# Second block: low-part weight splits of the state-space loop moved to GpSimd, and earlier starts for the output and merge products

A Trainium2 kernel in raw Bass, reviewed for correctness before it was run.

## The reference

~~~python
import jax, jax.numpy as jnp
from jax import lax
import numpy as np
import math
D_MODEL = 1024
BATCH = 1
SEQ = 512
DEPTH = 1
HEAD_DIM = 64
D_MIX = D_MODEL
D_CONV = D_MIX // 2
D_ATTN = D_MIX - D_CONV
N_HEADS = D_ATTN // HEAD_DIM
CONV_WIDTH = 3
DILATED_BRANCHES = ((128, 1), (512, 4), (2048, 16))
BLOCK = 128
D_FF = ((-(-8 * D_MODEL // 3) + 255) // 256) * 256
D_IN = 3 * D_CONV + 3 * D_ATTN
EPS = 1e-6
def rms_norm(x, g):
    xf = x.astype(jnp.float32)
    y = xf * lax.rsqrt(jnp.mean(xf * xf, axis=-1, keepdims=True) + EPS)
    return (y * g.astype(jnp.float32)).astype(x.dtype)
def short_conv(u, w):
    return lax.conv_general_dilated(
        u, w[:, None, :].astype(u.dtype), window_strides=(1,),
        padding=[(CONV_WIDTH - 1, 0)], dimension_numbers=("NWC", "WIO", "NWC"),
        feature_group_count=u.shape[-1])
def dilated_branch(q, k, v, window, dil):
    B, S, H, dh = q.shape
    M = S // dil
    L = window // dil
    nb = -(-M // BLOCK)
    Mp = nb * BLOCK
    pad = Mp - M
    def to_sub(t):
        return t.reshape(B, M, dil, H, dh).transpose(0, 2, 1, 3, 4).reshape(B * dil, M, H, dh)
    qs, ks, vs = to_sub(q), to_sub(k), to_sub(v)
    Bd = B * dil
    qb = jnp.pad(qs, ((0, 0), (0, pad), (0, 0), (0, 0))).reshape(Bd, nb, BLOCK, H, dh)
    def band(t):
        tp = jnp.pad(t, ((0, 0), (BLOCK, pad), (0, 0), (0, 0)))
        prev = tp[:, :Mp].reshape(Bd, nb, BLOCK, H, dh)
        cur = tp[:, BLOCK:].reshape(Bd, nb, BLOCK, H, dh)
        return jnp.concatenate([prev, cur], axis=2)
    kw, vw = band(ks), band(vs)
    s = jnp.einsum("bnqhd,bnkhd->bnhqk", qb, kw, preferred_element_type=jnp.float32)
    i = jnp.arange(BLOCK)[:, None]
    j = jnp.arange(2 * BLOCK)[None, :]
    dist = BLOCK + i - j
    kpos = (jnp.arange(nb)[:, None, None] - 1) * BLOCK + j[None]
    valid = ((dist >= 0) & (dist <= L))[None] & (kpos >= 0)
    s = jnp.where(valid[None, :, None], s, -jnp.inf)
    m = jnp.max(s, axis=-1, keepdims=True)
    e = jnp.exp(s - m)
    den = jnp.sum(e, axis=-1, keepdims=True)
    p = e / den
    lse = (m + jnp.log(den))[..., 0]
    o = jnp.einsum("bnhqk,bnkhd->bnqhd", p.astype(vw.dtype), vw)
    o = o.reshape(Bd, Mp, H, dh)[:, :M]
    lse = lse.transpose(0, 1, 3, 2).reshape(Bd, Mp, H)[:, :M]
    o = o.reshape(B, dil, M, H, dh).transpose(0, 2, 1, 3, 4).reshape(B, S, H, dh)
    lse = lse.reshape(B, dil, M, H).transpose(0, 2, 1, 3).reshape(B, S, H)
    return o, lse
def dilated_mixture(q, k, v):
    outs, lses = [], []
    for window, dil in DILATED_BRANCHES:
        o, lse = dilated_branch(q, k, v, window, dil)
        outs.append(o)
        lses.append(lse)
    w = jax.nn.softmax(jnp.stack(lses, axis=0), axis=0)
    o = jnp.sum(w[..., None] * jnp.stack(outs, axis=0).astype(jnp.float32), axis=0)
    return o.astype(q.dtype)
def first_inputs(seed: int = 0) -> dict:
    key = jax.random.key(seed)
    ks = jax.random.split(key, 13)
    f32 = jnp.float32
    def gain(k_, n):
        return 1.0 + 0.05 * jax.random.normal(k_, (DEPTH, n), f32)
    return {
        "x": jax.random.normal(ks[0], (BATCH, SEQ, D_MODEL), f32),
        "g_mix": gain(ks[1], D_MODEL),
        "w_in": jax.random.normal(ks[2], (DEPTH, D_MODEL, D_IN), f32) * D_MODEL ** -0.5,
        "conv_w": jax.random.normal(ks[3], (DEPTH, CONV_WIDTH, D_CONV), f32) * CONV_WIDTH ** -0.5,
        "g_q": gain(ks[4], HEAD_DIM),
        "g_k": gain(ks[5], HEAD_DIM),
        "g_conv_out": gain(ks[6], D_CONV),
        "g_attn_out": gain(ks[7], D_ATTN),
        "w_out": jax.random.normal(ks[8], (DEPTH, D_MIX, D_MODEL), f32) * D_MIX ** -0.5,
        "g_ffn": gain(ks[9], D_MODEL),
        "w_gate": jax.random.normal(ks[10], (DEPTH, D_MODEL, D_FF), f32) * D_MODEL ** -0.5,
        "w_up": jax.random.normal(ks[11], (DEPTH, D_MODEL, D_FF), f32) * D_MODEL ** -0.5,
        "w_down": jax.random.normal(ks[12], (DEPTH, D_FF, D_MODEL), f32) * D_FF ** -0.5,
    }
def first_block(x, g_mix, w_in, conv_w, g_q, g_k, g_conv_out, g_attn_out, w_out,
              g_ffn, w_gate, w_up, w_down):
    B, S, _ = x.shape
    splits = [D_CONV, 2 * D_CONV, 3 * D_CONV, 3 * D_CONV + D_ATTN, 3 * D_CONV + 2 * D_ATTN]
    for l in range(DEPTH):
        h = rms_norm(x, g_mix[l])
        z = h @ w_in[l]
        u, gb, gc, q, k, v = jnp.split(z, splits, axis=-1)
        y_conv = gb * short_conv(gc * u, conv_w[l])
        q = rms_norm(q.reshape(B, S, N_HEADS, HEAD_DIM), g_q[l]) * (HEAD_DIM ** -0.5)
        k = rms_norm(k.reshape(B, S, N_HEADS, HEAD_DIM), g_k[l])
        v = v.reshape(B, S, N_HEADS, HEAD_DIM)
        y_attn = dilated_mixture(q, k, v).reshape(B, S, D_ATTN)
        mix = jnp.concatenate([rms_norm(y_conv, g_conv_out[l]),
                               rms_norm(y_attn, g_attn_out[l])], axis=-1)
        x = x + mix @ w_out[l]
        h = rms_norm(x, g_ffn[l])
        x = x + (jax.nn.silu(h @ w_gate[l]) * (h @ w_up[l])) @ w_down[l]
    return x
SSM_WIDTH = D_MODEL // 2
SSM_GROUP = 16
SSM_GROUPS = SSM_WIDTH // SSM_GROUP
SSM_STATE = 64
SSM_CHUNK_MAX = 512
DT_MIN = 1e-3
DT_MAX = 1e-1
ATTN_HEADS = 8
ATTN_WIDTH = ATTN_HEADS * HEAD_DIM
IDX_HEADS = 8
IDX_DIM = 64
IDX_SCALE = (IDX_HEADS * IDX_DIM) ** -0.5
TOPK_MAX = 256
Q_BLOCK = 128
RMS_EPS = 1e-6
IN_WIDTHS = (
    SSM_WIDTH,
    SSM_WIDTH,
    ATTN_WIDTH,
    HEAD_DIM,
    HEAD_DIM,
    ATTN_WIDTH,
    IDX_HEADS * IDX_DIM,
    IDX_DIM,
    IDX_HEADS,
    D_MODEL,
    D_MODEL,
)
IN_COLS = sum(IN_WIDTHS)
IN_SPLITS = tuple(int(s) for s in np.cumsum(IN_WIDTHS)[:-1])
def rms_norm_2(x, g):
    x32 = x.astype(jnp.float32)
    y = x32 * lax.rsqrt(jnp.mean(x32 * x32, axis=-1, keepdims=True) + RMS_EPS)
    return (y * g.astype(jnp.float32)).astype(x.dtype)
def _complex_affine_combine(e1, e2):
    a1r, a1i, b1r, b1i = e1
    a2r, a2i, b2r, b2i = e2
    return (a1r * a2r - a1i * a2i,
            a1r * a2i + a1i * a2r,
            a2r * b1r - a2i * b1i + b2r,
            a2r * b1i + a2i * b1r + b2i)
def s5_mixer(u, a_re, a_im, b_re, b_im, c_re, c_im, d_skip, log_dt):
    bsz, seq_len, _ = u.shape
    f32 = jnp.float32
    ar, ai = a_re.astype(f32), a_im.astype(f32)
    dt = jnp.exp(log_dt.astype(f32))[:, None]
    mag = jnp.exp(ar * dt)
    abar_r, abar_i = mag * jnp.cos(ai * dt), mag * jnp.sin(ai * dt)
    den = ar * ar + ai * ai
    nr = abar_r - 1.0
    cr = (nr * ar + abar_i * ai) / den
    ci = (abar_i * ar - nr * ai) / den
    br, bi = b_re.astype(f32), b_im.astype(f32)
    bb_r = cr[..., None] * br - ci[..., None] * bi
    bb_i = cr[..., None] * bi + ci[..., None] * br
    cre, cim = c_re.astype(f32), c_im.astype(f32)
    chunk = math.gcd(seq_len, SSM_CHUNK_MAX)
    n_chunks = seq_len // chunk
    ug = u.astype(f32).reshape(bsz, n_chunks, chunk, SSM_GROUPS, SSM_GROUP)
    ug = ug.transpose(1, 0, 2, 3, 4)
    def chunk_step(h0, u_c):
        h0r, h0i = h0
        bu_r = jnp.einsum('btgp,gnp->btgn', u_c, bb_r)
        bu_i = jnp.einsum('btgp,gnp->btgn', u_c, bb_i)
        a_r = jnp.broadcast_to(abar_r, bu_r.shape)
        a_i = jnp.broadcast_to(abar_i, bu_i.shape)
        cum_r, cum_i, hl_r, hl_i = lax.associative_scan(
            _complex_affine_combine, (a_r, a_i, bu_r, bu_i), axis=1)
        h_r = hl_r + cum_r * h0r[:, None] - cum_i * h0i[:, None]
        h_i = hl_i + cum_r * h0i[:, None] + cum_i * h0r[:, None]
        y = (jnp.einsum('btgn,gpn->btgp', h_r, cre)
             - jnp.einsum('btgn,gpn->btgp', h_i, cim))
        return (h_r[:, -1], h_i[:, -1]), y
    h_init = (jnp.zeros((bsz, SSM_GROUPS, SSM_STATE), f32),
              jnp.zeros((bsz, SSM_GROUPS, SSM_STATE), f32))
    _, y = lax.scan(chunk_step, h_init, ug)
    y = y.transpose(1, 0, 2, 3, 4).reshape(bsz, seq_len, SSM_WIDTH)
    y = y + d_skip.astype(f32) * u.astype(f32)
    return y.astype(u.dtype)
def dsa_mixer(q, k, v, q_idx, k_idx, w_idx):
    bsz, seq_len = q.shape[0], q.shape[1]
    f32 = jnp.float32
    top_k = min(TOPK_MAX, seq_len // 4)
    n_blocks = seq_len // Q_BLOCK
    key_pos = jnp.arange(seq_len)
    k_idx32 = k_idx.astype(f32)
    attn_scale = HEAD_DIM ** -0.5
    def to_blocks(t):
        return t.reshape((bsz, n_blocks, Q_BLOCK) + t.shape[2:]).swapaxes(0, 1)
    def block(args):
        blk, qb, qib, wb = args
        q_pos = blk * Q_BLOCK + jnp.arange(Q_BLOCK)
        causal = key_pos[None, :] <= q_pos[:, None]
        s = jax.nn.relu(jnp.einsum('bqhd,bkd->bqhk', qib.astype(f32), k_idx32)) * IDX_SCALE
        score = jnp.einsum('bqh,bqhk->bqk', wb.astype(f32), s)
        score = jnp.where(causal[None], score, -jnp.inf)
        _, sel = lax.top_k(score, top_k)
        valid = sel <= q_pos[None, :, None]
        k_sel = jax.vmap(lambda kk, ii: kk[ii])(k, sel)
        v_sel = jax.vmap(lambda vv, ii: vv[ii])(v, sel)
        logits = jnp.einsum('bqhd,bqkd->bqhk', qb.astype(f32), k_sel.astype(f32)) * attn_scale
        logits = jnp.where(valid[:, :, None, :], logits, -jnp.inf)
        p = jax.nn.softmax(logits, axis=-1)
        o = jnp.einsum('bqhk,bqkd->bqhd', p, v_sel.astype(f32))
        return o.astype(qb.dtype)
    out = lax.map(block, (jnp.arange(n_blocks), to_blocks(q), to_blocks(q_idx), to_blocks(w_idx)))
    return out.swapaxes(0, 1).reshape(bsz, seq_len, ATTN_WIDTH)
def hybrid_layer(x, c, norm_g, w_mod, b_mod, w_in, a_re, a_im, b_re, b_im, c_re, c_im,
                 d_skip, log_dt, w_glu, b_glu, w_a_o, w_b_o, w_out):
    bsz, seq_len, _ = x.shape
    mod = jax.nn.silu(c) @ w_mod + b_mod
    shift, scale, gate = jnp.split(mod, 3, axis=-1)
    h = rms_norm_2(x, norm_g) * (1 + scale[:, None]) + shift[:, None]
    proj = h @ w_in
    xa, za, q, k, v, zb, qi, ki, wi, ga, gb = jnp.split(proj, IN_SPLITS, axis=-1)
    ya = jax.nn.gelu(s5_mixer(xa, a_re, a_im, b_re, b_im, c_re, c_im, d_skip, log_dt))
    g = ya @ w_glu + b_glu
    ya = g[..., :SSM_WIDTH] * jax.nn.sigmoid(g[..., SSM_WIDTH:])
    ya = (ya * jax.nn.silu(za)) @ w_a_o
    yb = dsa_mixer(q.reshape(bsz, seq_len, ATTN_HEADS, HEAD_DIM), k, v,
                   qi.reshape(bsz, seq_len, IDX_HEADS, IDX_DIM), ki, wi)
    yb = (yb * jax.nn.silu(zb)) @ w_b_o
    merged = jax.nn.sigmoid(ga) * ya + jax.nn.sigmoid(gb) * yb
    return x + gate[:, None] * (merged @ w_out)
def second_inputs(seed: int = 0) -> dict:
    key = jax.random.key(seed)
    ks = jax.random.split(key, 20)
    f32 = jnp.float32
    G, N, P = SSM_GROUPS, SSM_STATE, SSM_GROUP
    def nrm(k, shape, std):
        return jax.random.normal(k, shape, f32) * std
    n_idx = jnp.arange(N, dtype=f32)
    return {
        "x": nrm(ks[0], (BATCH, SEQ, D_MODEL), 1.0),
        "c": nrm(ks[1], (BATCH, D_MODEL), 1.0),
        "norm_g": 1.0 + nrm(ks[2], (DEPTH, D_MODEL), 0.02),
        "w_mod": nrm(ks[3], (DEPTH, D_MODEL, 3 * D_MODEL), 0.5 * D_MODEL ** -0.5),
        "b_mod": nrm(ks[4], (DEPTH, 3 * D_MODEL), 0.01),
        "w_in": nrm(ks[5], (DEPTH, D_MODEL, IN_COLS), D_MODEL ** -0.5),
        "a_re": -0.5 + nrm(ks[6], (DEPTH, G, N), 0.01),
        "a_im": math.pi * n_idx + nrm(ks[7], (DEPTH, G, N), 0.01),
        "b_re": nrm(ks[8], (DEPTH, G, N, P), (2 * P) ** -0.5),
        "b_im": nrm(ks[9], (DEPTH, G, N, P), (2 * P) ** -0.5),
        "c_re": nrm(ks[10], (DEPTH, G, P, N), N ** -0.5),
        "c_im": nrm(ks[11], (DEPTH, G, P, N), N ** -0.5),
        "d_skip": nrm(ks[12], (DEPTH, SSM_WIDTH), 1.0),
        "log_dt": jax.random.uniform(ks[13], (DEPTH, G), f32,
                                     minval=math.log(DT_MIN), maxval=math.log(DT_MAX)),
        "w_glu": nrm(ks[14], (DEPTH, SSM_WIDTH, 2 * SSM_WIDTH), SSM_WIDTH ** -0.5),
        "b_glu": nrm(ks[15], (DEPTH, 2 * SSM_WIDTH), 0.01),
        "w_a_o": nrm(ks[16], (DEPTH, SSM_WIDTH, D_MODEL), SSM_WIDTH ** -0.5),
        "w_b_o": nrm(ks[17], (DEPTH, ATTN_WIDTH, D_MODEL), ATTN_WIDTH ** -0.5),
        "w_out": nrm(ks[18], (DEPTH, D_MODEL, D_MODEL), D_MODEL ** -0.5),
        "final_g": 1.0 + nrm(ks[19], (D_MODEL,), 0.02),
    }
def second_block(x, c, norm_g, w_mod, b_mod, w_in, a_re, a_im, b_re, b_im, c_re, c_im,
              d_skip, log_dt, w_glu, b_glu, w_a_o, w_b_o, w_out, final_g):
    for l in range(DEPTH):
        x = hybrid_layer(x, c, norm_g[l], w_mod[l], b_mod[l], w_in[l], a_re[l], a_im[l],
                         b_re[l], b_im[l], c_re[l], c_im[l], d_skip[l], log_dt[l],
                         w_glu[l], b_glu[l], w_a_o[l], w_b_o[l], w_out[l])
    return rms_norm_2(x, final_g)
def setup_inputs(seed=0):
    out = dict(first_inputs(seed))
    for name, value in second_inputs(seed + 1).items():
        if name != "x":
            out[name + "_2"] = value
    return out
def reference(
    x, g_mix, w_in, conv_w, g_q, g_k, g_conv_out, g_attn_out, w_out, g_ffn, w_gate, w_up,
    w_down, c_2, norm_g_2, w_mod_2, b_mod_2, w_in_2, a_re_2, a_im_2, b_re_2, b_im_2, c_re_2,
    c_im_2, d_skip_2, log_dt_2, w_glu_2, b_glu_2, w_a_o_2, w_b_o_2, w_out_2, final_g_2,
):
    x = first_block(
        x, g_mix, w_in, conv_w, g_q, g_k, g_conv_out, g_attn_out, w_out, g_ffn, w_gate, w_up,
        w_down,
    )
    return second_block(
        x, c_2, norm_g_2, w_mod_2, b_mod_2, w_in_2, a_re_2, a_im_2, b_re_2, b_im_2, c_re_2,
        c_im_2, d_skip_2, log_dt_2, w_glu_2, b_glu_2, w_a_o_2, w_b_o_2, w_out_2, final_g_2,
    )
_drawn_inputs = setup_inputs
def setup_inputs(seed=0):
    import zlib
    import numpy as np
    out = dict(_drawn_inputs(seed))
    spreads = {}
    factors = {'norm_g_2': 8.0,
     'b_mod_2': 8.0,
     'a_re_2': 64.0,
     'a_im_2': 64.0,
     'b_re_2': 64.0,
     'b_im_2': 64.0,
     'c_re_2': 64.0,
     'c_im_2': 64.0,
     'log_dt_2': 64.0,
     'b_glu_2': 57.596}
    for name, (base, spread) in spreads.items():
        noise = np.random.default_rng([zlib.crc32(name.encode()), seed]).standard_normal(out[name].shape)
        drawn = base * np.exp(spread * noise) if base else spread * noise
        out[name] = __import__('jax').numpy.asarray(drawn.astype(out[name].dtype))
    for name, factor in factors.items():
        out[name] = (out[name] * factor).astype(out[name].dtype)
    return out
~~~

## The kernel before

This version passed the check below.

Parts that the change does not touch are left out, as marked.

~~~python
import concourse.bass as bass
from concourse import mybir
from contextlib import ExitStack
import numpy as np
F32 = mybir.dt.float32
F32R = mybir.dt.float32r
I32 = mybir.dt.int32
ALU = mybir.AluOpType
ACT = mybir.ActivationFunctionType
AX = mybir.AxisListType
P = 128
S = 512
TB = S // P
D = 1024
KD = D // P
HALF = D // 2
KH = HALF // P
HD = 64
NPAIR = 4
FF = ((-(-8 * D // 3) + 255) // 256) * 256
KF = FF // P
EPS = 1e-6
NEG = -1e30
GONE = -3e38
TOPK = min(256, S // 4)
ROUNDS = TOPK // 8
IDX_SCALE = float((8 * 64) ** -0.5)
G2, NST, GP = 32, 64, 16
NCH = G2 * NST // P
LEVELS = 9
MIX_STEPS, S5_STEPS = 9, 32
Z_U, Z_GB, Z_GC, Z_Q, Z_K, Z_V = (j * HALF for j in range(6))
Y_XA, Y_ZA, Y_Q, Y_K, Y_ZB, Y_QI, Y_KI, Y_WI = 0, 512, 1024, 1536, 1664, 2176, 2688, 2752
Y_GA, Y_GB = 2760, 3784
NKI = Y_GA - Y_KI
N_MIX = 0
N_WO = N_MIX + 24
N_FF = N_WO + KD
N_DN = N_FF + 2 * KF
N_KV = N_DN + KF
N_IX = N_KV + 2
N_S5 = N_IX + 2 * NPAIR
N_AT = N_S5 + 24
N_AB = N_AT + 8
N_O2 = N_AB + 8
N_END = N_O2 + KD
CB = [0, 128, 384, 768, 1280]
OFF = [0, 512, 896, 1152, 1280]
V_GMIX, V_CONV, V_GCONV, V_GATT, V_GFFN, V_C, V_NG, V_BMOD, V_BGLU, V_DSK, V_FG, V_GQ, V_GK = \
    0, 8, 20, 24, 28, 36, 44, 52, 76, 84, 88, 96, 97
NV1 = 98
W_ARE, W_AIM, W_LDT = 0, 16, 32
# ... lines 53 to 63 left out
def gfree_count(n):
    return n // 2 - (KF // 2 if n >= N_KV else 0)
class Steps:
    def __init__(self, eng, sem):
        self.eng, self.sem, self.base, self.k, self.i, self.per = eng, sem, 0, 0, None, 0
    def mark(self, ins):
        ins.then_inc(self.sem, 1)
        self.k += 1
        return self.k
    def need(self, k=None):
        k = self.k if k is None else k
        self.eng.wait_ge(self.sem, self.base + k if self.i is None else self.i * self.per + (self.base + k))
    def enter(self, i, per):
        self.base, self.k, self.i, self.per = self.base + self.k, 0, i, per
# ... lines 78 to 80 left out
def program(nc, io):
# ... lines 82 to 84 left out
    out = io[-1]
    e_dram = nc.dram_tensor("rotations", [NCH, P, 2, S], F32, kind="Internal").ap()
    with ExitStack() as ctx:
        base = (nc.sbuf_base + 63) // 64 * 64
        top = [base]
        def at(name, shape, dt=F32, off=None):
            size = 4 * int(np.prod(shape[1:]))
            if off is None:
                off = top[0]
                top[0] += (size + 31) // 32 * 32
            return nc.alloc_sbuf_tensor_at(name, shape, dt, offset=off)
        def sem(name):
            return ctx.enter_context(nc.semaphore(name))
        PB = [ctx.enter_context(nc.psum_tensor(f"bank{b}", [P, S], F32)) for b in range(8)]
        SB, TBANK, OB = (PB[4], PB[5], PB[6], PB[2]), (PB[6], PB[2], PB[4], PB[5]), PB[7]
        xT = at("xT", [P, KD, S])
        hH, hL = at("hH", [P, KD, S], F32R), at("hL", [P, KD, S], F32R)
        raw = [at(f"raw{s}", [P, 1024]) for s in range(2)]
        wH = [at(f"wH{s}", [P, 1024], F32R) for s in range(2)]
        wL = [at(f"wL{s}", [P, 1024], F32R) for s in range(2)]
        cst = at("cst", [P, C_M1])
        vec, svec = at("vec", [P, NV1]), at("svec", [P, NV2])
        ones = at("ones", [P, P])
        epst = at("epst", [P, 1])
        csil, mod, gs = at("csil", [P, KD]), at("mod", [P, 3 * KD]), at("gs", [P, KD])
        mx, nmx, rs, rinv = (at(n, [P, 8]) for n in ("mx", "nmx", "rs", "rinv"))
        sm = at("sm", [P, 24])
        sp = at("sp", [P, 20, NCH])
        spi = at("spi", [P, NCH], I32)
        hbg, ldt = at("hbg", [P, KH]), at("ldt", [P, 2])
        m8 = at("m8", [P, 3, 8])
# ... lines 116 to 121 left out
        (qraw, kraw, vT, u_s, sqq, sqk, rq, rk, cv, yc, sqc, yo, sqa) = (
            at(n, [P, S], F32, A0 + 2048 * j) for j, n in enumerate(names))
        cuP = at("cuP", [P, S + 2], F32, A0 + 2048 * 13)
        mixH, mixL = at("mixH", [P, KD, S], F32R, A0 + 32768), at("mixL", [P, KD, S], F32R, A0 + 49152)
# ... lines 126 to 145 left out
        L = at("L", [P, 2, CB[4]], F32, B0)
# ... lines 147 to 223 left out
        def freed(eng, s):
            eng.wait_ge(gfree[s.par], s.gf + 1)
        def blk(t, k):
            return t[:, k * P:(k + 1) * P]
        block = ctx.enter_context(nc.Block())
        @block.sync
        def _(sp_):
# ... lines 231 to 235 left out
            def load(s, src, width=P, shape=KD):
                wait(sp_, lo_done, s.n - 1)
                dst = raw[s.par][:].rearrange("p (k c) -> p k c", k=shape)[:, :, 0:width]
                sp_.dma_start(dst, src).then_inc(w_full[s.par], 16)
# ... lines 240 to 277 left out
            def at_(i, last):
                s = Slot(N_AT + 1, 0, 2, i)
                wait(sp_, lo_done, s.n - 1)
                for e in range(2):
                    dst = raw[s.par][:].rearrange("p (k e c) -> p k e c", k=KH, e=2)[:, :, e, :]
                    src = w_glu_2[0].rearrange("(k p) c -> p k c", p=P)[:, :, bass.ds(i * P + e * HALF, P)]
                    sp_.dma_start(dst, src).then_inc(glu_full if e else w_full[s.par], 16)
                if not last:
                    load(Slot(N_AT + 1, 1, 2, i), cols(w_in_2, i * P + (Y_Q + P)))
# ... lines 287 to 300 left out
        def _(pool):
            g = nc.gpsimd
            pool.dma_start(row1[V_CONV:V_CONV + 12, :],
                           conv_w.rearrange("a w (n p) -> (a w n) p", p=P)).then_inc(vecp_in, 16)
            pool.dma_start(row1[V_FG:V_FG + 8, :], final_g_2.rearrange("(n p) -> n p", p=P)).then_inc(vecp_in, 16)
            for r, v in ((V_GQ, g_q), (V_GK, g_k)):
                for e in range(2):
                    pool.dma_start(row1[r:r + 1, e * HD:(e + 1) * HD], v).then_inc(vecp_in, 16)
            pool.dma_start(mask1[:], consts[:, C_M1:C_END]).then_inc(mask_in, 16)
            g.memset(macc[:], 0.0)
            g.memset(ssc[:], 0.0)
            g.memset(ssa[:], 0.0).then_inc(init_p, 1)
            with pool.Fori(0, NPAIR) as i:
                for m in range(6):
                    pool.wait_ge(m_used, i * 6 + (m + 2))
                    pool.dma_start(mraw[m % 2][:], w_mod_2[0][bass.ds(i * (2 * P) + (m // 3) * P, P),
                                                             (m % 3) * D:(m % 3 + 1) * D]).then_inc(m_full[m % 2], 16)
            pool.wait_ge(pw_rdy, 1)
            pool.wait_ge(pv, 2 * NPAIR)
            st = Steps(pool, pstep)
            with pool.Fori(0, NCH // 2) as i:
                st.enter(i, 1 + 6 * LEVELS)
                g.memset(eb[:, :, 0, 0:1], 1.0)
                st.mark(g.memset(eb[:, :, 1, 0:1], 0.0))
                for k in range(LEVELS):
# ... lines 326 to 334 left out
                    st.need(last - 2)
                    st.mark(g.tensor_tensor(eb[:, :, 0, n:2 * n], m[0], m[1], ALU.subtract))
                    st.need(last)
                    st.mark(g.tensor_tensor(eb[:, :, 1, n:2 * n], m[2], m[3], ALU.add))
                st.need()
                for c in range(2):
                    pool.dma_start(e_dram[bass.ds(i * 2 + c, 1)].rearrange("a p e t -> (a p) e t"),
                                   eb[:, c]).then_inc(e_out, 16)
                pool.wait_ge(e_out, i * 32 + 32)
                st.leave(NCH // 2)
            pool.wait_ge(slot_used, N_DN + KF)
            for e, (b, c) in enumerate(((b_re_2, c_re_2), (b_im_2, c_im_2))):
                pool.dma_start(braw[:, e], b[0].rearrange("(s g) n p -> (g n) s p", g=2)).then_inc(s5_in, 16)
                pool.dma_start(craw[:, e], c[0].rearrange("(k g) p n -> (g p) k n", g=8)).then_inc(s5_in, 16)
            pool.wait_ge(s5_ev, 2)
            pool.wait_ge(s5_cv, 1)
            pool.wait_ge(r_used, 6 * NPAIR + 3)
            st.mark(g.memset(cpS[:], 0.0))
            st.need()
            def input_matrix(j):
                g.tensor_copy(bbS[:], dynj(bbT, j)).then_inc(bb_rdy, 1)
            def dynj(t, j):
                return t[:, :, j, :] if isinstance(j, int) else t[:, :, bass.ds(j, 1), :].rearrange("p e j n -> p e (j n)")
            def rotations(c, i):
                pool.wait_ge(e_used, i * 4 + (c + 1))
                src = e_dram[bass.ds(i * 4 + c, 1)] if not isinstance(i, int) else e_dram[i * 4 + c:i * 4 + c + 1]
                pool.dma_start(ebuf[c % 2][:], src.rearrange("a p e t -> (a p) e t")).then_inc(e_full[c % 2], 16)
            def s5(j, last):
                for c in range(4):
                    q = j * 4 + c
                    if not (last and c == 3):
                        rotations(c + 1, j)
                    pool.wait_ge(bu_free, q + 3)
                    g.tensor_tensor(t1[:], t1[:], t2[:], ALU.add).then_inc(rot_rdy, 1)
                    g.tensor_tensor(t3[:], t3[:], t4[:], ALU.subtract).then_inc(rot_rdy, 1)
                    if c == 3 and not last:
                        pool.wait_ge(bu_done, q + 1)
                        input_matrix(j + 1)
                    pool.wait_ge(y_mm, q + 1)
                    if c == 0:
                        dsk = vec[:, j + V_DSK:j + V_DSK + 1] if isinstance(j, int) else vec[:, bass.ds(j + V_DSK, 1)]
                        g.tensor_tensor(dgS[:], ident, dsk.broadcast_to([P, P]), ALU.mult)
                    g.tensor_copy(cpS[:, c, :, 32 * c:32 * c + 32], dynj(cTt, q))
                    pool.wait_ge(e_used, q + 3)
                    g.tensor_tensor((hr0, hr1)[c % 2][:], t1[:], t2[:], ALU.subtract)
                    g.tensor_tensor((hi0, hi1)[c % 2][:], t3[:], t4[:], ALU.add).then_inc(h_rdy, 1)
            input_matrix(0)
            rotations(0, 0)
            with pool.Fori(0, KH - 1) as j:
                s5(j, False)
            s5(KH - 1, True)
        @block.tensor
        def _(pe):
            mm = nc.tensor.matmul
            def transposes(dst, srcs, idn=ident):
                for t, src in enumerate(srcs):
                    m, kk = src.shape[1], src.shape[0]
                    ins = nc.tensor.transpose(dst[0:m, t * P:t * P + kk], src, idn[0:kk, 0:kk])
                return ins
            def products(s, terms):
                pe.wait_ge(lo_done, s.n + 1)
                for k, rh, rl, o, a, z in terms:
                    mm(o, blk(wH[s.par], k), rh, start=a, stop=False)
                    mm(o, blk(wH[s.par], k), rl, start=False, stop=False)
                    ins = mm(o, blk(wL[s.par], k), rh, start=False, stop=z)
                ins.then_inc(slot_used, 1)
            def project(s, m=P, each=None):
                wait(pe, gfree[s.par], s.gf)
                pe.wait_ge(lo_done, s.n + 1)
                o = PB[s.par][0:m, :]
                for k in range(KD):
                    a, b = wH[s.par][:, k * P:k * P + m], wL[s.par][:, k * P:k * P + m]
                    if each is not None:
                        pe.wait_ge(each, k + 1)
                    mm(o, a, hH[:, k, :], start=(k == 0), stop=False)
                    mm(o, a, hL[:, k, :], start=False, stop=False)
                    ins = mm(o, b, hH[:, k, :], start=False, stop=(k == KD - 1))
                ins.then_inc(slot_used, 1)
            def scores(a, q, k):
                for hh in range(2):
                    r = slice(HD * hh, HD * hh + HD)
# ... lines 416 to 420 left out
            def blkc(b):
                return slice(b * P, (b + 1) * P)
            def attend(a, v, vcol):
                for hh in range(2):
# ... lines 425 to 443 left out
            for t in range(TB):
                pe.wait_ge(x_in[t], 16)
                for k in range(KD):
                    if t == 0 and k == KD - 1:
                        pe.wait_ge(vec_cp, 1)
                    ins = transposes(PB[k][:, t * P:(t + 1) * P], [x_tok[:, t, k * P:(k + 1) * P]])
# ... lines 450 to 459 left out
            def qkv(first, i, each=None):
                for j in range(3):
                    project(Slot(first, j, 6, i), each=None if j else each)
            def head_sums(a, ks):
                freed(pe, ks)
                pe.wait_ge(sc_free, a * 8 + 4)
                for e, sq in enumerate((sqq, sqk)):
                    mm(SB[e][:], bdones, sq[:], start=True, stop=True).then_inc(ss_mm, 1)
            def mix(i, last):
                for j in range(3):
                    project(Slot(3, j, 6, i))
                freed(pe, Slot(2, 0, 6, i))
                transposes(PB[3], [vT[:, blkc(b)] for b in range(TB)]).then_inc(vtr, 1)
                pe.wait_ge(ss_rd, i * 2 + 2)
                pe.wait_ge(qn_rdy, i + 1)
                scores(i, qn, kn)
                if not last:
                    qkv(6, i)
                if last:
                    pe.wait_ge(cv_split, 1)
                    for s in range(2):
                        pe.wait_ge(gfree[s], Slot(N_WO, s).gf)
                        out_half(Slot(N_WO, s), 0)
                pe.wait_ge(vt_done, i + 1)
                attend(i, vtok, lambda hh: slice(HD * hh, HD * hh + HD))
                if not last:
                    head_sums(i + 1, Slot(7, 0, 6, i))
            def out_half(sl, half):
                pe.wait_ge(lo_done, sl.n + 1)
                o = PB[sl.par + 2 * half]
                for k in range(half * KH, half * KH + KH):
                    a, z = k % KH == 0, k % KH == KH - 1
                    mm(o[:], blk(wH[sl.par], k), mixH[:, k, :], start=a, stop=False)
                    mm(o[:], blk(wH[sl.par], k), mixL[:, k, :], start=False, stop=False)
                    ins = mm(o[:], blk(wL[sl.par], k), mixH[:, k, :], start=False, stop=z)
                if half:
                    ins.then_inc(slot_used, 1)
            qkv(0, 0, h1_done)
            freed(pe, Slot(0, 2))
            head_sums(0, Slot(1))
            with pe.Fori(0, NPAIR - 1) as i:
                mix(i, False)
            mix(NPAIR - 1, True)
            pe.wait_ge(m_used, 6 * NPAIR + 3)
            for c in range(3 * KD):
                ins = mm(PB[3][:, c:c + 1], macc[:, blkc(c)], ones[:, 0:1], start=True, stop=True)
            ins.then_inc(mod_mm, 1)
            pe.wait_ge(ssum, 1)
# ... lines 508 to 513 left out
            with pe.Fori(1, KD // 2) as i:
                for s in range(2):
                    sl = Slot(N_WO, s, 2, i)
                    pe.wait_ge(gfree[s], sl.gf)
                    out_half(sl, 0)
                    out_half(sl, 1)
# ... lines 520 to 526 left out
            def down(i, first, last):
                for s in range(2):
                    sl = Slot(N_DN, s, 2, i)
                    pe.wait_ge(lo_done, sl.n + 1)
                    kf = i * 2 + s
                    rh, rl = (t[:, bass.ds(kf, 1), :].rearrange("p k t -> p (k t)") if not isinstance(i, int)
# ... lines 533 to 535 left out
                    for d in (range(KD) if not first or s else (2, 3, 4, 5, 6, 7, 0, 1)):
# ... lines 537 to 542 left out
                        if z and d < KD - 1:
                            ins.then_inc(dn_done, 1)
                    ins.then_inc(slot_used, 1)
            down(0, True, False)
            with pe.Fori(1, KF // 2 - 1) as i:
# ... lines 548 to 583 left out
            def y_out(j, c):
                pe.wait_ge(h_rdy, j * 4 + (c + 2))
                if c == 0:
                    pe.wait_ge(y_free, j + 1)
                    mm(OB[:], dgS[:], xaS[:], start=True, stop=False, skip_group_check=True)
                for e, h in enumerate(((hr0, hr1)[c % 2], (hi0, hi1)[c % 2])):
                    ins = mm(OB[:], cpS[:, c, e, :], h[:], start=False, stop=(c == 3 and e == 1), skip_group_check=True)
                ins.then_inc(y_mm, 1)
            def b_in(j, c):
# ... lines 593 to 597 left out
                for e in range(2):
                    ins = mm((SB if c % 2 == 0 else TBANK)[e][:], bbS[r, e, :], xaS[r, :], start=True, stop=True)
                ins.then_inc(bu_done, 1)
            def s5(j, last):
                for c in range(4):
                    if c:
                        b_in(j, c)
                    project(Slot(N_S5 + 1, c, 6, j))
                    if c:
                        y_out(j, c - 1)
                if not last:
                    project(Slot(N_S5 + 1, 4, 6, j))
                project(Slot(N_S5 + 1, 4 if last else 5, 6, j))
                if not last:
                    b_in(j + 1, 0)
                y_out(j, 3)
            b_in(0, 0)
            with pe.Fori(0, KH - 1) as j:
                s5(j, False)
            s5(KH - 1, True)
            project(Slot(N_AT))
            freed(pe, Slot(N_AT))
            pe.wait_ge(bu_free, NCH + 2)
            pe.wait_ge(y_free, KH + 1)
            scores(NPAIR, qn, kn)
            pe.wait_ge(ya_done, KH + 1)
            def att(i, last):
                sl = Slot(N_AT + 1, 0, 2, i)
                pe.wait_ge(gfree[1], sl.gf)
                products(sl, [(2 * k + e, yaH[:, k, :], yaL[:, k, :], PB[1 + 2 * e][:], k == 0, k == KH - 1)
                              for e in range(2) for k in range(KH)])
                if not last:
                    project(Slot(N_AT + 1, 1, 2, i))
                attend(i + NPAIR, vt2, lambda hh: slice(0, HD))
                if not last:
                    freed(pe, Slot(N_AT + 1, 1, 2, i))
                    scores(i + (NPAIR + 1), qn, kn)
            with pe.Fori(0, NPAIR - 1) as i:
                att(i, False)
            att(NPAIR - 1, True)
            pe.wait_ge(y2_done, KH)
            pe.wait_ge(yb_done, KH)
            with pe.Fori(0, KD // 2) as i:
                for s, (rh, rl) in enumerate(((y2H, y2L), (ybH, ybL))):
                    sl = Slot(N_AB, s, 2, i)
                    pe.wait_ge(gfree[s], sl.gf)
                    products(sl, [(2 * k + e, rh[:, k, :], rl[:, k, :], PB[s + 2 * e][:], k == 0, k == KH - 1)
                                  for e in range(2) for k in range(KH)])
            def to_tokens(i):
                for s in range(2):
                    pe.wait_ge(xf_rdy, i * 2 + (s + 1))
                    wait(pe, ot_done, i * 2 + 1)
                    transposes(TBANK[s], [(t3, t4)[s][:, blkc(b)] for b in range(TB)]).then_inc(xf_tr, 1)
            project(Slot(N_O2, 0), each=mg_done)
            project(Slot(N_O2, 1))
            with pe.Fori(0, KD // 2 - 1) as i:
                project(Slot(N_O2, 2, 2, i))
                to_tokens(i)
                project(Slot(N_O2, 3, 2, i))
            to_tokens(KD // 2 - 1)
            pe.wait_ge(ssum, 4)
            for t in range(TB):
                ins = mm(PB[4][:, t:t + 1], gr[:, blkc(t)], ones[:, 0:1], start=True, stop=True)
            ins.then_inc(ssm, 1)
        @block.scalar
        def _(act):
            A = nc.scalar.activation
            def copy(o, i_, scale=1.0):
                return A(o, i_, ACT.Copy, scale=scale)
            def split_hi(s):
                act.wait_ge(w_full[s.par], s.half * 16 + 16)
                wait(act, slot_used, s.n - 1)
                copy(wH[s.par][:], raw[s.par][:]).then_inc(hi_done, 1)
            def used(s):
                act.wait_ge(slot_used, s.n + 1)
            def rsqrt(o, ps, scale, k, done):
                act.wait_ge(ssm, k)
# ... lines 675 to 709 left out
            def qkv(first, i, a):
# ... lines 711 to 713 left out
                for sl, dst, sq in ((s[0], qraw, sqq), (s[1], kraw, sqk)):
                    used(sl)
                    copy(dst[:], PB[sl.par][:])
                    A(sq[:], PB[sl.par][:], ACT.Square).then_inc(gfree[sl.par], 1)
                    split_hi(sl.next())
                used(s[2])
                wait(act, vtr, a)
                copy(vT[:], PB[s[2].par][:]).then_inc(gfree[s[2].par], 1)
            def head_rsqrt(a):
                for e, r in enumerate((rq, rk)):
# ... lines 724 to 741 left out
            def mix(i, last):
# ... lines 743 to 745 left out
                if not (isinstance(i, int) and i == 0):
                    wait(act, ych, i + 1)
                copy(u_s[:], PB[u.par][:]).then_inc(gfree[u.par], 1)
                split_hi(u.next())
                used(gc)
# ... lines 751 to 817 left out
            act.wait_ge(e_out, 16 * NCH)
            copy(kvraw[:], PB[0][:]).then_inc(gfree[0], 1)
            split_hi(kv.next())
            used(ki)
            copy(kiraw[0:NKI, :], PB[1][0:NKI, :]).then_inc(gfree[1], 1)
            split_hi(ki.next())
            for e in range(2):
# ... lines 825 to 832 left out
            with act.Fori(0, NPAIR) as i:
                q, z = Slot(N_IX, 0, 2, i), Slot(N_IX, 1, 2, i)
                used(q)
                wait(act, ix_ready, i * 6 + 1)
                copy(qn[:], PB[0][:]).then_inc(gfree[0], 1)
                split_hi(q.next())
                used(z)
                for hh in range(2):
                    for b in range(1, TB):
# ... lines 842 to 844 left out
                        A(relu_b[u % 2][:, 0:P * (b + 1)], SB[u % 2][:, 0:P * (b + 1)], ACT.Relu,
                          scale=IDX_SCALE).then_inc(relu_rdy, 1)
                A(dyn(szb, i), PB[1][:], ACT.Silu).then_inc(gfree[1], 1)
                split_hi(z.next())
            xa = Slot(N_S5)
            used(xa)
            copy(xaS[:], PB[xa.par][:]).then_inc(xa_rdy, 1)
            act.wait_ge(xa_rdy, 1)
            act.nop().then_inc(gfree[xa.par], 1)
            split_hi(xa.next())
            def s5(j, last):
                for c in range(4):
                    s = Slot(N_S5 + 1, c, 6, j)
                    used(s)
                    A(dyn((tga, tgb)[c % 2], j * 2 + c // 2), PB[s.par][:], ACT.Tanh, scale=0.5).then_inc(gfree[s.par], 1)
                    split_hi(s.next())
                if not last:
# ... lines 862 to 864 left out
                    act.wait_ge(xa_rdy, j + 2)
                    act.nop().then_inc(gfree[s.par], 1)
                    split_hi(s.next())
                s = Slot(N_S5 + 1, 4 if last else 5, 6, j)
                used(s)
                A(dyn(sza, j), PB[s.par][:], ACT.Silu).then_inc(gfree[s.par], 1)
                if last:
                    act.wait_ge(glu_full, 16)
# ... lines 873 to 883 left out
            used(q)
            copy(qn[:], PB[0][:], HD ** -0.5).then_inc(gfree[0], 1)
            split_hi(q.next())
            def att(i, last):
# ... lines 888 to 892 left out
                split_hi(s.next())
                A(thg[:], PB[3][:], ACT.Tanh, bias=hbg[:, bass.ds(i, 1)], scale=0.5).then_inc(th_rdy, 1)
                freed(act, s)
                copy(dyn(y2H, i), dyn(sza, i), 0.5).then_inc(y2h, 1)
                if not last:
                    s = Slot(N_AT + 1, 1, 2, i)
                    used(s)
                    copy(qn[:], PB[0][:], HD ** -0.5).then_inc(gfree[0], 1)
                p_evac(i + NPAIR)
                if not last:
                    split_hi(s.next())
                act.wait_ge(o_free, i + (NPAIR + 1) + 1)
                copy(dyn(ybH, i), dyn(szb, i)).then_inc(ybh, 1)
            with act.Fori(0, NPAIR - 1) as i:
                att(i, False)
# ... lines 908 to 936 left out
        def _(dve):
            v = nc.vector
            TT, TS, STT = v.tensor_tensor, v.tensor_scalar, v.scalar_tensor_tensor
            MU, AD, SU = ALU.mult, ALU.add, ALU.subtract
# ... lines 941 to 944 left out
            def col(t, k):
                return t[:, bass.ds(k, 1)] if not isinstance(k, int) else t[:, k:k + 1]
            def split_lo(s):
                dve.wait_ge(hi_done, s.n + 1)
                TT(wL[s.par][:], raw[s.par][:], wH[s.par][:].bitcast(F32), SU).then_inc(lo_done, 1)
            def used(s):
                dve.wait_ge(slot_used, s.n + 1)
            def newton(r, ss, scale, ta, tb):
                mark(TS(ta, ss, scale, EPS, MU, AD))
# ... lines 954 to 979 left out
            MAGIC, PI, TWO_PI = 12582912.0, 3.1415925, 6.283185307179586
# ... lines 981 to 1064 left out
            def mix(i, last):
# ... lines 1066 to 1071 left out
                need()
                TS(cv[:], cuP[:, 2:S + 2], col(vec, i + (V_CONV + 8)), None, MU).then_inc(gfree[gc.par], 1)
                split_lo(gc.next())
                freed(dve, gc)
# ... lines 1076 to 1080 left out
                wait(dve, ych, i + 1)
                TT(yc[:], PB[gb.par][:], cv[:], MU).then_inc(gfree[gb.par], 1)
                score_max(i, [mask1[:, S - P * (b + 1):S] for b in range(TB)])
                split_lo(gb.next())
# ... lines 1085 to 1087 left out
                if last:
                    need()
                    dve.nop().then_inc(cv_split, 1)
                mod_rows(i, range(0, 2))
                normalise(i)
# ... lines 1093 to 1122 left out
            with dve.Fori(0, KD // 2) as i:
                st.enter(i, 8)
                for s in range(2):
                    sl, d = Slot(N_WO, s, 2, i), i * 2 + s
                    used(sl)
                    mark(TT(wo1[:], PB[s][:], rc[:], MU))
                    TT(wo2[:], PB[2 + s][:], ra[:], MU).then_inc(gfree[s], 1)
                    need()
                    mark(TT(dyn(xT, d), dyn(xT, d), wo1[:], AD))
# ... lines 1132 to 1145 left out
            def gate(i):
                g_, u_ = Slot(N_FF, 0, 2, i), Slot(N_FF, 1, 2, i)
                used(g_)
                TT(gt[:], PB[0][:], r1[:], MU).then_inc(gfree[0], 1)
                split_lo(g_.next())
                used(u_)
                TT(ut[:], PB[1][:], r1[:], MU).then_inc(gfree[1], 1)
                split_lo(u_.next())
                dve.wait_ge(sg_rdy, i + 1)
# ... lines 1155 to 1204 left out
            for d in range(KD):
                if d < KD - 1:
                    dve.wait_ge(dn_done, d + 1)
                else:
                    dve.wait_ge(slot_used, N_DN + KF)
                TT(xT[:, d, :], xT[:, d, :], PB[d][:], AD).then_inc(x1_rdy, 1)
            v.memset(cTt[:], 0.0)
# ... lines 1212 to 1253 left out
            with dve.Fori(0, NPAIR) as i:
                q, z = Slot(N_IX, 0, 2, i), Slot(N_IX, 1, 2, i)
                split_lo(q.next())
                for hh in range(2):
                    for b in range(1, TB):
# ... lines 1259 to 1262 left out
                        STT(sc, relu_b[u % 2][:, 0:P * (b + 1)], wtok[:, b, bass.ds(i * 2 + hh, 1)], sc, MU, AD
                            ).then_inc(r_used, 1)
                split_lo(z.next())
            dve.wait_ge(r_used, 6 * NPAIR + 3)
            for b in range(1, TB):
# ... lines 1268 to 1283 left out
                STT(dyn(yaL, j), yg[:], 1.0, dyn(yaH, j).bitcast(F32), MU, SU).then_inc(ya_done, 1)
            def s5(j, last):
                for c in range(4):
                    q = j * 4 + c
                    br, bi = (b[:] for b in (SB if c % 2 == 0 else TBANK)[0:2])
                    co, si = ebuf[c % 2][:, 0, :], ebuf[c % 2][:, 1, :]
                    dve.wait_ge(bu_done, q + 1)
                    dve.wait_ge(e_full[c % 2], j * 32 + 16 * (c // 2 + 1))
                    dve.wait_ge(h_rdy, q + 1)
                    TT(t1[:], br, co, MU)
                    TT(t2[:], bi, si, MU)
                    TT(t3[:], bi, co, MU)
                    TT(t4[:], br, si, MU).then_inc(bu_free, 1)
                    best8()
                    m = st.k
                    if c == 3:
                        split_lo(Slot(N_S5 + 1, c, 6, j).next())
                    if c == 0 and not (isinstance(j, int) and j == 0):
                        gelu_low(j - 1)
                    mg = par(1)[:, bass.ds(q, 1)] if not isinstance(q, int) else par(1)[:, q:q + 1]
                    dve.wait_ge(rot_rdy, q * 2 + 1)
                    settled(dve)
                    a = mark(v.tensor_tensor_scan(gr[:], mg.broadcast_to([P, S]), t1[:], 0.0, MU, AD))
                    dve.wait_ge(rot_rdy, q * 2 + 2)
                    settled(dve)
                    mark(v.tensor_tensor_scan(gi[:], mg.broadcast_to([P, S]), t3[:], 0.0, MU, AD))
                    need(a)
                    TT(t1[:], gr[:], co, MU)
                    need()
                    TT(t2[:], gi[:], si, MU)
                    TT(t3[:], gr[:], si, MU)
                    TT(t4[:], gi[:], co, MU).then_inc(e_used, 1)
                    if c < 3:
                        split_lo(Slot(N_S5 + 1, c, 6, j).next())
                    take8(m)
                    if c == 3 and not last:
                        split_lo(Slot(N_S5 + 1, 4, 6, j).next())
                split_lo(Slot(N_S5 + 1, 4 if last else 5, 6, j).next())
            split_lo(Slot(N_S5).next())
            s5(0, False)
            with dve.Fori(1, KH - 1) as j:
                st.enter(j - 1, S5_STEPS)
                s5(j, False)
                st.leave(KH - 2)
            s5(KH - 1, True)
            gelu_low(KH - 1)
            need()
            mark(TT(work[:, P:CB[4]], work[:, P:CB[4]], score[:, P:CB[4]], ALU.is_lt))
            need()
            mark(TS(score[:, P:CB[4]], work[:, P:CB[4]], -1.0, -NEG, AD, MU))
            mark(TS(score[:, 0:P], diag, NEG, None, MU))
            need()
            masks = [score[:, CB[b]:CB[b + 1]] for b in range(TB)]
            split_lo(Slot(N_AT).next())
            score_max(NPAIR, masks)
            def att(i, last):
                normalise(i + NPAIR)
                s = Slot(N_AT + 1, 0, 2, i)
                used(s)
                mark(STT(dyn(sza, i), PB[1][:], col(vec, i + V_BGLU), dyn(sza, i), AD, MU))
                split_lo(s.next())
                need()
                dve.wait_ge(th_rdy, i + 1)
                STT(dyn(sza, i), thg[:], 1.0, dyn(sza, i), AD, MU).then_inc(gfree[1], 1)
                dve.wait_ge(y2h, i + 1)
                STT(dyn(y2L, i), dyn(sza, i), 0.5, dyn(y2H, i).bitcast(F32), MU, SU).then_inc(y2_done, 1)
                dve.wait_ge(pv, (i + NPAIR) * 2 + 2)
                TT(dyn(szb, i), OB[:], dyn(szb, i), MU).then_inc(o_free, 1)
                if not last:
                    score_max(i + (NPAIR + 1), masks)
                    split_lo(Slot(N_AT + 1, 1, 2, i).next())
                dve.wait_ge(o_free, i + (NPAIR + 1) + 1)
                dve.wait_ge(ybh, i + 1)
                STT(dyn(ybL, i), dyn(szb, i), 1.0, dyn(ybH, i).bitcast(F32), MU, SU).then_inc(yb_done, 1)
            with dve.Fori(0, NPAIR - 1) as i:
                st.enter(i, 3)
                att(i, False)
                st.leave(NPAIR - 1)
            att(NPAIR - 1, True)
            with dve.Fori(0, KD // 2) as i:
                st.enter(i, 3)
                for s, tg in enumerate((tga, tgb)):
                    sl = Slot(N_AB, s, 2, i)
                    used(sl)
                    t0 = mark(STT(dyn(tg, i * 2), dyn(tg, i * 2), 1.0, PB[s][:], AD, MU))
                    STT(dyn(tg, i * 2 + 1), dyn(tg, i * 2 + 1), 1.0, PB[s + 2][:], AD, MU).then_inc(gfree[s], 1)
                    split_lo(sl.next())
                need()
                freed(dve, sl)
                for e in range(2):
                    d = i * 2 + e
                    TT(dyn(tga, d), dyn(tga, d), dyn(tgb, d), AD).then_inc(mg_rdy, 1)
                for e in range(2):
                    d = i * 2 + e
                    dve.wait_ge(mgh, d + 1)
                    STT(dyn(hL, d), dyn(tga, d), 0.5, dyn(hH, d).bitcast(F32), MU, SU).then_inc(mg_done, 1)
                mark(v.memset(m8[:, 0, 0:1], 0.0))
                st.leave(KD // 2)
            mark(v.memset(gr[:], 0.0))
            need()
            def residual(i, j, last=False):
# ... lines 1385 to 1387 left out
                if not last:
                    dve.wait_ge(x3_rdy, d + 1)
                    v.memset(m8[:, 1, 0:1], 0.0).then_inc(gfree[s], 1)
                    split_lo(sl.next())
            def tokens(i):
                for s in range(2):
# ... lines 1394 to 1418 left out
_INS = ["x", "g_mix", "w_in", "conv_w", "g_q", "g_k", "g_conv_out", "g_attn_out", "w_out", "g_ffn", "w_gate", "w_up",
        "w_down", "c_2", "norm_g_2", "w_mod_2", "b_mod_2", "w_in_2", "a_re_2", "a_im_2", "b_re_2", "b_im_2", "c_re_2",
        "c_im_2", "d_skip_2", "log_dt_2", "w_glu_2", "b_glu_2", "w_a_o_2", "w_b_o_2", "w_out_2", "final_g_2"]
def kernel(**inputs):
# ... lines 1423 to 1426 left out
    for name in _INS + ["constants"]:
        a = constants() if name == "constants" else np.ascontiguousarray(inputs[name])
        arrays[f"in_{name}_dram"] = a
        args.append(nc.dram_tensor(f"in_{name}_dram", a.shape, mybir.dt.from_np(a.dtype), kind="ExternalInput").ap())
    args.append(nc.dram_tensor("out_0_dram", (1, S, D), F32, kind="ExternalOutput").ap())
# ... lines 1432 to 1435 left out
~~~

## The change

The change takes the weight low-part subtraction (`wL = raw - wH`) off the busy Vector engine during the state-space loop and runs it on GpSimd, handing the `lo_done` sequence over and back. It also lets TensorE start work earlier. The first half of the output projection waits for `cv_split` only at its last conv chunk. Three quarters of the first merge products run before the last attention pair, in banks 0 and 3, which that pair does not use.

~~~diff
--- before.py
+++ after.py
@@ -96,8 +96,9 @@
         def sem(name):
             return ctx.enter_context(nc.semaphore(name))
         PB = [ctx.enter_context(nc.psum_tensor(f"bank{b}", [P, S], F32)) for b in range(8)]
         SB, TBANK, OB = (PB[4], PB[5], PB[6], PB[2]), (PB[6], PB[2], PB[4], PB[5]), PB[7]
+        AB = ((PB[0], PB[3]), (PB[1], PB[2]))
         xT = at("xT", [P, KD, S])
         hH, hL = at("hH", [P, KD, S], F32R), at("hL", [P, KD, S], F32R)
         raw = [at(f"raw{s}", [P, 1024]) for s in range(2)]
         wH = [at(f"wH{s}", [P, 1024], F32R) for s in range(2)]
@@ -350,8 +351,13 @@
             pool.wait_ge(s5_cv, 1)
             pool.wait_ge(r_used, 6 * NPAIR + 3)
             st.mark(g.memset(cpS[:], 0.0))
             st.need()
+            def split_lo(s):
+                pool.wait_ge(lo_done, s.n)
+                pool.wait_ge(hi_done, s.n + 1)
+                g.tensor_tensor(wL[s.par][:], raw[s.par][:], wH[s.par][:].bitcast(F32), ALU.subtract
+                                ).then_inc(lo_done, 1)
             def input_matrix(j):
                 g.tensor_copy(bbS[:], dynj(bbT, j)).then_inc(bb_rdy, 1)
             def dynj(t, j):
                 return t[:, :, j, :] if isinstance(j, int) else t[:, :, bass.ds(j, 1), :].rearrange("p e j n -> p e (j n)")
@@ -374,11 +380,15 @@
                     if c == 0:
                         dsk = vec[:, j + V_DSK:j + V_DSK + 1] if isinstance(j, int) else vec[:, bass.ds(j + V_DSK, 1)]
                         g.tensor_tensor(dgS[:], ident, dsk.broadcast_to([P, P]), ALU.mult)
                     g.tensor_copy(cpS[:, c, :, 32 * c:32 * c + 32], dynj(cTt, q))
+                    split_lo(Slot(N_S5 + 1, c, 6, j).next())
                     pool.wait_ge(e_used, q + 3)
                     g.tensor_tensor((hr0, hr1)[c % 2][:], t1[:], t2[:], ALU.subtract)
                     g.tensor_tensor((hi0, hi1)[c % 2][:], t3[:], t4[:], ALU.add).then_inc(h_rdy, 1)
+                    if c == 3 and not last:
+                        split_lo(Slot(N_S5 + 1, 4, 6, j).next())
+                split_lo(Slot(N_S5 + 1, 4 if last else 5, 6, j).next())
             input_matrix(0)
             rotations(0, 0)
             with pool.Fori(0, KH - 1) as j:
                 s5(j, False)
@@ -396,9 +406,10 @@
                 for k, rh, rl, o, a, z in terms:
                     mm(o, blk(wH[s.par], k), rh, start=a, stop=False)
                     mm(o, blk(wH[s.par], k), rl, start=False, stop=False)
                     ins = mm(o, blk(wL[s.par], k), rh, start=False, stop=z)
-                ins.then_inc(slot_used, 1)
+                if z:
+                    ins.then_inc(slot_used, 1)
             def project(s, m=P, each=None):
                 wait(pe, gfree[s.par], s.gf)
                 pe.wait_ge(lo_done, s.n + 1)
                 o = PB[s.par][0:m, :]
@@ -475,9 +486,8 @@
                 scores(i, qn, kn)
                 if not last:
                     qkv(6, i)
                 if last:
-                    pe.wait_ge(cv_split, 1)
                     for s in range(2):
                         pe.wait_ge(gfree[s], Slot(N_WO, s).gf)
                         out_half(Slot(N_WO, s), 0)
                 pe.wait_ge(vt_done, i + 1)
@@ -488,8 +498,10 @@
                 pe.wait_ge(lo_done, sl.n + 1)
                 o = PB[sl.par + 2 * half]
                 for k in range(half * KH, half * KH + KH):
                     a, z = k % KH == 0, k % KH == KH - 1
+                    if k == KH - 1:
+                        pe.wait_ge(cv_split, 1)
                     mm(o[:], blk(wH[sl.par], k), mixH[:, k, :], start=a, stop=False)
                     mm(o[:], blk(wH[sl.par], k), mixL[:, k, :], start=False, stop=False)
                     ins = mm(o[:], blk(wL[sl.par], k), mixH[:, k, :], start=False, stop=z)
                 if half:
@@ -620,30 +632,41 @@
             pe.wait_ge(bu_free, NCH + 2)
             pe.wait_ge(y_free, KH + 1)
             scores(NPAIR, qn, kn)
             pe.wait_ge(ya_done, KH + 1)
+            def ab_terms(s, e, ks):
+                rh, rl = ((y2H, y2L), (ybH, ybL))[s]
+                return [(2 * k + e, rh[:, k, :], rl[:, k, :], AB[s][e][:], k == 0, k == KH - 1) for k in ks]
             def att(i, last):
                 sl = Slot(N_AT + 1, 0, 2, i)
                 pe.wait_ge(gfree[1], sl.gf)
                 products(sl, [(2 * k + e, yaH[:, k, :], yaL[:, k, :], PB[1 + 2 * e][:], k == 0, k == KH - 1)
                               for e in range(2) for k in range(KH)])
                 if not last:
                     project(Slot(N_AT + 1, 1, 2, i))
+                else:
+                    pe.wait_ge(gfree[0], Slot(N_AB).gf)
+                    pe.wait_ge(y2_done, KH - 1)
+                    products(Slot(N_AB), ab_terms(0, 0, range(KH - 1)))
+                    pe.wait_ge(th_rdy, KH)
+                    products(Slot(N_AB), ab_terms(0, 1, range(KH - 1)))
                 attend(i + NPAIR, vt2, lambda hh: slice(0, HD))
                 if not last:
                     freed(pe, Slot(N_AT + 1, 1, 2, i))
                     scores(i + (NPAIR + 1), qn, kn)
             with pe.Fori(0, NPAIR - 1) as i:
                 att(i, False)
             att(NPAIR - 1, True)
             pe.wait_ge(y2_done, KH)
+            products(Slot(N_AB), ab_terms(0, 0, [KH - 1]) + ab_terms(0, 1, [KH - 1]))
+            pe.wait_ge(gfree[1], Slot(N_AB, 1).gf)
             pe.wait_ge(yb_done, KH)
-            with pe.Fori(0, KD // 2) as i:
-                for s, (rh, rl) in enumerate(((y2H, y2L), (ybH, ybL))):
+            products(Slot(N_AB, 1), ab_terms(1, 0, range(KH)) + ab_terms(1, 1, range(KH)))
+            with pe.Fori(1, KD // 2) as i:
+                for s in range(2):
                     sl = Slot(N_AB, s, 2, i)
                     pe.wait_ge(gfree[s], sl.gf)
-                    products(sl, [(2 * k + e, rh[:, k, :], rl[:, k, :], PB[s + 2 * e][:], k == 0, k == KH - 1)
-                                  for e in range(2) for k in range(KH)])
+                    products(sl, ab_terms(s, 0, range(KH)) + ab_terms(s, 1, range(KH)))
             def to_tokens(i):
                 for s in range(2):
                     pe.wait_ge(xf_rdy, i * 2 + (s + 1))
                     wait(pe, ot_done, i * 2 + 1)
@@ -1295,10 +1318,8 @@
                     TT(t3[:], bi, co, MU)
                     TT(t4[:], br, si, MU).then_inc(bu_free, 1)
                     best8()
                     m = st.k
-                    if c == 3:
-                        split_lo(Slot(N_S5 + 1, c, 6, j).next())
                     if c == 0 and not (isinstance(j, int) and j == 0):
                         gelu_low(j - 1)
                     mg = par(1)[:, bass.ds(q, 1)] if not isinstance(q, int) else par(1)[:, q:q + 1]
                     dve.wait_ge(rot_rdy, q * 2 + 1)
@@ -1312,14 +1333,9 @@
                     need()
                     TT(t2[:], gi[:], si, MU)
                     TT(t3[:], gr[:], si, MU)
                     TT(t4[:], gi[:], co, MU).then_inc(e_used, 1)
-                    if c < 3:
-                        split_lo(Slot(N_S5 + 1, c, 6, j).next())
                     take8(m)
-                    if c == 3 and not last:
-                        split_lo(Slot(N_S5 + 1, 4, 6, j).next())
-                split_lo(Slot(N_S5 + 1, 4 if last else 5, 6, j).next())
             split_lo(Slot(N_S5).next())
             s5(0, False)
             with dve.Fori(1, KH - 1) as j:
                 st.enter(j - 1, S5_STEPS)
@@ -1332,8 +1348,9 @@
             need()
             mark(TS(score[:, P:CB[4]], work[:, P:CB[4]], -1.0, -NEG, AD, MU))
             mark(TS(score[:, 0:P], diag, NEG, None, MU))
             need()
+            dve.wait_ge(lo_done, N_AT + 1)
             masks = [score[:, CB[b]:CB[b + 1]] for b in range(TB)]
             split_lo(Slot(N_AT).next())
             score_max(NPAIR, masks)
             def att(i, last):
@@ -1364,10 +1381,10 @@
                 st.enter(i, 3)
                 for s, tg in enumerate((tga, tgb)):
                     sl = Slot(N_AB, s, 2, i)
                     used(sl)
-                    t0 = mark(STT(dyn(tg, i * 2), dyn(tg, i * 2), 1.0, PB[s][:], AD, MU))
-                    STT(dyn(tg, i * 2 + 1), dyn(tg, i * 2 + 1), 1.0, PB[s + 2][:], AD, MU).then_inc(gfree[s], 1)
+                    t0 = mark(STT(dyn(tg, i * 2), dyn(tg, i * 2), 1.0, AB[s][0][:], AD, MU))
+                    STT(dyn(tg, i * 2 + 1), dyn(tg, i * 2 + 1), 1.0, AB[s][1][:], AD, MU).then_inc(gfree[s], 1)
                     split_lo(sl.next())
                 need()
                 freed(dve, sl)
                 for e in range(2):
~~~

## The check

The check is the build for the chip, then a run in the instruction-level simulator with its race detector on. The run must end, and the outputs must be finite and agree with the reference within bounds. The ways it can end:

A. it passes
B. a data race: two accesses to the same memory (SBUF, PSUM or DRAM) that nothing orders, a PSUM bank conflict among them
C. a semaphore race: a wait that different increments can meet, or an increment or clear that is not ordered with a wait and can change what the wait sees
D. deadlock or hang: instructions wait on each other for ever, whether the build finds the cycle, the simulator stops, or the run times out
E. NaN or inf turns up in an output or on the way
F. wrong values: finite, but they differ from the reference by more than the check allows
G. a read of memory that was never written or still holds another tile's data, or an access out of bounds
H. the build refuses the kernel: no space, an operand or instruction that the hardware rules do not allow, or a check of the builder such as low-precision accumulation
I. the chip stops the program with an error

## The review, before the run

**Slot arithmetic.** KF = 22, so N_WO = 24, N_S5 = 108, N_AT = 132, N_AB = 140. `.next()` must be n+2. ACT waits `glu_full` just before splitting the successor of slot 131, and the GLU weights are slot 133. TensorE also needs slots 24 and 25 together in the last `mix`.

**`lo_done`, hand-over to GpSimd.** DVE's last split before the loop is slot 110. GpSimd's first is slot 111, guarded by `pool.wait_ge(lo_done, s.n)`, i.e. 111. This is ordered.

**Inside the loop.** GpSimd splits 111+6j to 116+6j for j = 0..2, then 129 to 132 and 133, the same order as DVE had. At (j, c) the split needs `hi_done` for slot 111+6j+c. That follows TensorE's use of slot 109+6j+c, whose low part came from DVE before the loop (slots 109 and 110) or from an earlier GpSimd step. No cycle was found. `wL[par]` reuse is covered by `hi_done`, behind which stands ACT's `slot_used` wait. `raw` reuse is covered by SP's `lo_done` wait.

**`lo_done`, hand-back to DVE.** This place deserves the least trust. DVE next splits `Slot(N_AT).next()` = 134, so slots 0..133 should be counted first, which is `lo_done >= 134`. The code says `dve.wait_ge(lo_done, N_AT + 1)`, which is 133 and covers only slots 0..132. GpSimd's own rule `wait_ge(lo_done, s.n)` would give 134 here.

Other edges that might order the two splits:
- DVE also waits `hi_done >= 135`. ACT's split of 134 needs `slot_used >= 133`, so TensorE has used slot 132, which needs only `lo_done >= 133`.
- SP's load of slot 134 waits `lo_done >= 133`.
- `gelu_low(KH - 1)` leads back to `h_rdy`, which GpSimd raises before its final `split_lo`.

None of these reaches GpSimd's increment for slot 133, so that increment and DVE's for slot 134 are unordered. TensorE's `products` on slot 133 waits `lo_done >= 134`, and DVE's increment can meet it without GpSimd's. If DVE's does, TensorE reads `wL[1]` while GpSimd may still write it. SP's wait of 134 before reloading `raw[1]` for slot 135 can be met by either increment. In the usual timing GpSimd finishes first and the values are right, but an order-based detector should object.

**`cv_split`.** Chunks 0..2 of `mixH`/`mixL` come from earlier trips. TensorE's `lo_done >= 25` is met by a DVE split in trip 3, after those writes. Chunk 3 still waits. Safe.

**Early merge products.**
- PB[0] is guarded by `gfree[0]` at 70 − 11 = 59, after ACT's last `qn` copy.
- PB[3] is guarded by `th_rdy >= 4`, after ACT's last tanh read.
- `y2_done >= 3` covers chunks 0..2, and slot 140's split belongs to the third `att` trip. None of these waits needs the last `attend`.
- The visible score, transpose and output banks are 2, 4, 5, 6 and 7, so PB[0] and PB[3] keep their partial sums.
- The partial calls end with `z` false, so `slot_used` rises once for slot 140, at the k = 3 terms, whose start flag is false.

**AB mapping.** TensorE and DVE both index `AB[s][e]`. PB[2], now in the s = 1 pair, is written after `yb_done >= 4`, beyond the last `attend`. Slot 141 waits `gfree[1]` at 59. Later trips wait on `gfree[s]`, raised after both banks are read. Safe.

**Build and numerics.** `products` does not pass `skip_group_check` although its groups now stay open across other banks' matmuls, while `y_out` does pass it. This is a small doubt. GpSimd touches only SBUF here, and the subtraction is the same one DVE did.

Chances: A 15%, B 12%, C 61%, D 4%, E 1%, F 2%, G 1%, H 3%, I 1%.

Forecast: C

## The result

The version failed with a semaphore race.

~~~text
SemaphoreRace: DVE (I-5897) increments semaphore 115:lo_done from 134 to 135 and is not ordered after SP (I-6344)'s wait for it >= 134, which can be met by Pool (I-1081) (incremented it to 134) and also by this update: on hardware the wait may pass after either.
~~~

## The repair

A later version passed the same check. Against the failing version:

~~~diff
--- before.py
+++ after.py
@@ -1343,19 +1343,19 @@
                 st.leave(KH - 2)
             s5(KH - 1, True)
             gelu_low(KH - 1)
             need()
             mark(TT(work[:, P:CB[4]], work[:, P:CB[4]], score[:, P:CB[4]], ALU.is_lt))
             need()
             mark(TS(score[:, P:CB[4]], work[:, P:CB[4]], -1.0, -NEG, AD, MU))
             mark(TS(score[:, 0:P], diag, NEG, None, MU))
             need()
-            dve.wait_ge(lo_done, N_AT + 1)
+            dve.wait_ge(lo_done, N_AT + 2)
             masks = [score[:, CB[b]:CB[b + 1]] for b in range(TB)]
             split_lo(Slot(N_AT).next())
             score_max(NPAIR, masks)
             def att(i, last):
                 normalise(i + NPAIR)
                 s = Slot(N_AT + 1, 0, 2, i)
                 used(s)
                 mark(STT(dyn(sza, i), PB[1][:], col(vec, i + V_BGLU), dyn(sza, i), AD, MU))
                 split_lo(s.next())
~~~

## Why

**The fault.** The change passes the `lo_done` sequence from DVE to GpSimd and back. GpSimd's `split_lo` begins with `pool.wait_ge(lo_done, s.n)`, so it starts slot n only when slots 0 to n-1 are counted. The way back has one hand-written wait on DVE, `dve.wait_ge(lo_done, N_AT + 1)`, and it is one too small.

KF is 22, so N_S5 = 108 and N_AT = 132. In the last call, `s5(KH - 1, True)`, GpSimd ends with `split_lo(Slot(N_S5 + 1, 4 if last else 5, 6, j).next())`. That slot is 109 + 4 + 18 = 131, and its successor is 133. Counting from slot 0, this split takes `lo_done` from 133 to 134.

DVE then runs `split_lo(Slot(N_AT).next())`, which is slot 134. Its increment should go from 134 to 135. Its guard asks only for 133, which the split of slot 132 already meets.

DVE's other wait inside `split_lo` is `hi_done >= 135`. ACT's copy for slot 134 needs `slot_used >= 133`, so TensorE must have used slot 132. Of `lo_done`, `project` asks no more than 133 for that. No edge in the printed code leads from GpSimd's split of slot 133 to DVE's split of slot 134.

**The message.** By the count, Pool's I-1081, which "incremented it to 134", is the split of slot 133. DVE's I-5897, from 134 to 135, is the split of slot 134.

SP's wait for 134 fits `wait(sp_, lo_done, s.n - 1)` for slot 135, the first load of `at_` at i = 1. That wait must mean that slot 133 has been split, because slots 133 and 135 share `raw[1]`. If DVE's increment comes first, the count reaches 134 without slot 133, and the wait passes all the same.

The values in the message show that GpSimd did come first in this run. The checker objects because nothing forces that order.

TensorE's wait for slot 133, `pe.wait_ge(lo_done, s.n + 1)` in `products`, also asks for 134, and DVE's increment can meet it without GpSimd's. The message names only SP.

**The repair.** One line changes: `N_AT + 1` becomes `N_AT + 2`, which is 134, the same as GpSimd's `s.n` rule for slot 134. DVE now raises `lo_done` only after GpSimd's increment to 134. Value 134 can then come only from slot 133, and DVE's step to 135 follows a count that already meets the wait.

This is a cure and not only silence. It orders the second split behind the completion of the first, which both SP and TensorE rely on. It adds no cycle that the check found: GpSimd's split of slot 133 waits for ACT's `hi_done` of 134, and the later version ran to the end and passed.

**What has no part in it.** The moved `cv_split` wait, the `AB` banks, the early merge products and the `if z:` on `slot_used` stay as they were in the version that passed. So do GpSimd's splits within the loop and the hand-over from DVE at slot 110.

**Not settled.** The body of the `wait` helper and most of `gelu_low` are left out, so the trip of SP's wait rests on the count. The output shows one report, so whether the checker would also have named TensorE's wait is unknown.

## On a chip

By the code it could do harm: if DVE's split overtook GpSimd's, SP could reload `raw[1]` while GpSimd still reads it, and TensorE could use an old `wL[1]` for slot 133, giving wrong values with no error. The order in the run was the right one and by the waits GpSimd can start earlier, so harm would need a late GpSimd. The Trainium skill's SBUF page gives one source of delay, since of a DVE instruction with two SBUF inputs and a GpSimd instruction that reads SBUF the second to issue waits until the first finishes; no chip run is shown.

## The review in hindsight

The review forecast C and named the line. The deciding step was to work out what DVE's next split needs and compare it with the guard: "slots 0..133 should be counted first, which is `lo_done >= 134`. The code says `dve.wait_ge(lo_done, N_AT + 1)`, which is 133".

It then looked for any other edge that could order the two splits, through `hi_done`, SP's load and `h_rdy`, and found that none reached GpSimd's last increment. It also named the reported wait in advance: SP's wait of 134 before `raw[1]` is loaded for slot 135.

Its remark that GpSimd finishes first in the usual timing agrees with the message, where Pool made the 134. One step was weaker than it reads: that `gelu_low(KH - 1)` "leads back to `h_rdy`" was stated although most of `gelu_low` is left out. The conclusion did not depend on the link being there, since `h_rdy` comes before the final split in any case.

## What to carry to other kernels

When increments of one counting semaphore move from one engine to another and back, check each hand-over for a wait on the exact count that the other engine leaves behind. Work out the slot number of the last increment on one side and the first on the other, and compare the wait with the full count. A wait that is one short can run in the right order and still let two increments meet the same later wait. Another wait on the path can stand in for it only if what it waits for is raised by, or ordered after, the previous owner's last increment.
